# A change to a kernel

A Trainium2 kernel in Tile. Each change is traced through the code before it is run; then its result is given, and at the end why.

## The inputs

From the reference program:

~~~python
D_MODEL = 1024
BATCH = 1
SEQ = 256
DEPTH = 2
MIX_WIDTH = 2 * D_MODEL
HEAD_DIM = 128
HGRN_WIDTH = MIX_WIDTH // 2
NSA_WIDTH = MIX_WIDTH - HGRN_WIDTH
HGRN_HEADS = HGRN_WIDTH // HEAD_DIM
NSA_HEADS = NSA_WIDTH // HEAD_DIM
NSA_KV_GROUPS = 2
NSA_HEADS_PER_GROUP = NSA_HEADS // NSA_KV_GROUPS
KV_WIDTH = NSA_KV_GROUPS * HEAD_DIM
N_BRANCHES = 3
HGRN_CHUNK = 64
CMP_BLOCK = 32
CMP_STRIDE = 16
SEL_BLOCK = 64
N_SELECT = 16
WINDOW = 512
Q_BLOCK = 128
ROPE_THETA = 500000.0
ROT_DIM = HEAD_DIM // 4
NORM_EPS = 1e-6
FORCE_SCORE = 1e4
IN_SPLITS = (HGRN_WIDTH, HGRN_WIDTH, HGRN_WIDTH, HGRN_WIDTH,
             NSA_WIDTH, KV_WIDTH, KV_WIDTH, KV_WIDTH, KV_WIDTH, KV_WIDTH, KV_WIDTH,
             NSA_HEADS * N_BRANCHES, NSA_WIDTH)
IN_COLS = sum(IN_SPLITS)
kernel_name = "hgrn2_nsa_parallel_hybrid"
_drawn_inputs = setup_inputs
def setup_inputs(seed: int = 0) -> dict:
    key = jax.random.key(seed)
    k = jax.random.split(key, 16)
    def nrm(kk, shape, scale):
        return jax.random.normal(kk, shape, jnp.float32) * scale
    L, D = CMP_BLOCK, HEAD_DIM
    return {
        "x": nrm(k[0], (BATCH, SEQ, D_MODEL), 1.0),
        "pre_norm": 1.0 + nrm(k[1], (DEPTH, D_MODEL), 0.02),
        "post_norm": 1.0 + nrm(k[2], (DEPTH, D_MODEL), 0.02),
        "w_in": nrm(k[3], (DEPTH, D_MODEL, IN_COLS), D_MODEL ** -0.5),
        "hgrn_lb_logits": nrm(k[4], (DEPTH, HGRN_WIDTH), 0.5),
        "hgrn_out_norm": 1.0 + nrm(k[5], (DEPTH, HEAD_DIM), 0.02),
        "cmp_pos_k": nrm(k[6], (DEPTH, L, D), 0.1),
        "cmp_w1_k": nrm(k[7], (DEPTH, L * D, D), (L * D) ** -0.5),
        "cmp_b1_k": nrm(k[8], (DEPTH, D), 0.01),
        "cmp_w2_k": nrm(k[9], (DEPTH, D, D), D ** -0.5),
        "cmp_pos_v": nrm(k[10], (DEPTH, L, D), 0.1),
        "cmp_w1_v": nrm(k[11], (DEPTH, L * D, D), (L * D) ** -0.5),
        "cmp_b1_v": nrm(k[12], (DEPTH, D), 0.01),
        "cmp_w2_v": nrm(k[13], (DEPTH, D, D), D ** -0.5),
        "w_out": nrm(k[14], (DEPTH, MIX_WIDTH, D_MODEL), MIX_WIDTH ** -0.5),
    }
def setup_inputs(seed=0):
    import zlib
    import numpy as np
    out = dict(_drawn_inputs(seed))
    spreads = {}
    factors = {'cmp_pos_k': 8.0, 'cmp_b1_k': 64.0, 'cmp_b1_v': 8.0}
    for name, (base, spread) in spreads.items():
        noise = np.random.default_rng([zlib.crc32(name.encode()), seed]).standard_normal(out[name].shape)
        drawn = base * np.exp(spread * noise) if base else spread * noise
        out[name] = __import__('jax').numpy.asarray(drawn.astype(out[name].dtype))
    for name, factor in factors.items():
        out[name] = (out[name] * factor).astype(out[name].dtype)
    return out
~~~

## The kernel

This version passes the check below. Parts that the changes do not touch are left out, as marked.

~~~python
import heapq
import numpy as np
from contextlib import ExitStack
import concourse.bass as bass
import concourse.tile as tile
import concourse.bacc as bacc
from concourse import mybir
from concourse.bass_utils import run_bass_kernel_spmd
F32 = mybir.dt.float32
F32R = mybir.dt.float32r
U8 = mybir.dt.uint8
BF = mybir.dt.bfloat16
AF = mybir.ActivationFunctionType
OP = mybir.AluOpType
AX = mybir.AxisListType
D = 1024
T = 256
DEPTH = 2
HD = 128
NH = 8
G = 2
KT = D // 128
NT = T // 128
NCMP = 15
RH = 16
EPS = 1e-6
NEG = -1e30
C_HQ, C_HF, C_HI, C_HZ, C_NQ = 0, 1024, 2048, 3072, 4096
C_KC, C_KS, C_KW, C_NG, C_NZ = 5120, 5632, 6144, 6656, 6680
SCALE = HD ** -0.5
LEVELS = (1, 2, 4, 8, 16, 32)
CTW = 544
SAFE = 1e-35
UW = 1072
RING = 8
LAG = 6.0
CS = (0.0, 3.0)
CP = (2.0, 3.0)
# ... lines 39 to 41 left out
LQ = 4.0
LK = 8.0
LH = 10.0
PW = 7.0
PS = 48.0
def shape_tables():
    def rope(pos, scale):
        inv = np.float32(500000.0) ** (np.float32(-2.0) * np.arange(RH, dtype=np.float32) / np.float32(32))
        ang = pos.astype(np.float32)[:, None] * inv.astype(np.float32)[None, :]
        c = np.cos(ang.astype(np.float64)).astype(np.float32)
        s = np.sin(ang.astype(np.float64)).astype(np.float32)
        return np.concatenate([c, c, -s, s], axis=1) * np.float32(scale)
    t = np.arange(T)
    j = np.arange(128)
    parts = [np.eye(128, dtype=np.float32)]
    for scale in (SCALE, 1.0):
        r = rope(t, scale)
        parts.append(r[:128])
        parts.append(r[128:])
    e = 16 * np.arange(NCMP) + 31
    rc = np.zeros((128, 64), np.float32)
    rc[:NCMP] = rope(e, 1.0)
    parts.append(rc)
    for a in range(NT):
        cm = np.where(e[None, :] <= (a * 128 + j)[:, None], 0.0, NEG)
        parts.append(np.concatenate([cm, np.full((128, 1), NEG / 10)], axis=1).astype(np.float32))
    sel = np.zeros((128, 2, 30), np.float32)
    for part in range(2):
        for a in range(2):
# ... lines 71 to 73 left out
            sel[34 * part + 32 + a, a, :] = 1.0
    parts.append(sel.reshape(128, 60))
    f = np.concatenate(parts, axis=1).astype(np.float32)
    f = np.ascontiguousarray(np.pad(f, ((0, 0), (0, CTW - f.shape[1]))))
    causal = np.where(j[None, :] <= j[:, None], 0.0, NEG).astype(np.float32)
# ... lines 79 to 81 left out
    for b in LEVELS:
        tt = np.concatenate([np.arange(x + b, x + 2 * b) for x in range(0, 128, 2 * b)])
        ms.append((j[:, None] // (2 * b) == tt[None, :] // (2 * b)) & (j[:, None] % (2 * b) < b))
    m = np.ascontiguousarray(np.concatenate(ms, axis=1).astype(np.float32))
    return f, f2, m
def build(ctx, tc, A, out):
    nc = tc.nc
    V, S, P = nc.vector, nc.scalar, nc.tensor
    cp = ctx.enter_context(tc.tile_pool(name="cp", bufs=1))
    wp = ctx.enter_context(tc.tile_pool(name="wp", bufs=1))
    sp = ctx.enter_context(tc.tile_pool(name="sp", bufs=2))
    pp = ctx.enter_context(tc.tile_pool(name="pp", bufs=1, space=bass.MemoryType.PSUM))
    def bank(tag, bufs):
        return pp.tile([128, 512], F32, name="ps_" + tag, tag=tag, bufs=bufs)
    def mmb():
        return bank("mm", 3)
    def sb_():
        return bank("s", 2)
    def tb():
        return bank("t", 2)
    def ob():
        return bank("o", 1)
    clock, heap, count = [0.0], [], [0]
    def later(lag, fn, ch):
        heapq.heappush(heap, (clock[0] + lag, count[0], ch, fn))
        count[0] += 1
    def tick(us):
        clock[0] += us
        while heap and heap[0][0] <= clock[0]:
            heapq.heappop(heap)[3]()
    def flush(*chs):
        while any(h[2] in chs for h in heap):
            due = min(h for h in heap if h[2] in chs)
            heap.remove(due)
            heapq.heapify(heap)
            due[3]()
    def quad(a, g, dt):
        return wp.tile([128, 4, 128], dt, name="q%d%d" % (a, g), tag="q%d%d" % (a, g), bufs=1)
    def slot(tag, dt=F32):
        return wp.tile([128, 1088 if tag in ("N0", "N1") else 1024], dt, name="s" + tag, tag=tag, bufs=1)
    def small(shape, nm, bufs=2):
        return sp.tile(shape, F32, name=nm, tag=nm, bufs=bufs)
    dp = ctx.enter_context(tc.tile_pool(name="dp", bufs=1, space=bass.MemoryType.DRAM))
    xs = dp.tile([T, D], F32, name="xs")
    def load_x(l, tiles=range(NT), parts=1):
        src = A["x"][0] if l == 0 else xs
        r = []
        n = D // parts
        for a in tiles:
            t = slot("B%d" % (2 + a))[:, :D]
            for q in range(parts):
                nc.sync.dma_start(out=t[:, q * n:(q + 1) * n], in_=src[a * 128:(a + 1) * 128, q * n:(q + 1) * n])
            r.append(t)
        return r
    def load_bc(tag, src, l):
        g = slot(tag)[:, :D]
        nc.sync.dma_start(out=g, in_=src[l:l + 1, :].to_broadcast([128, D]))
        return [g[:, 0:512], g[:, 512:1024]]
    def in_group(l, c0, n):
        w = A["w_in"][l].rearrange("(k p) n -> p k n", p=128)
        return [(w[:, 2 * u:2 * u + 2, c0:c0 + n], (2, n)) for u in range(KT // 2)]
    def in_pairs(l, c0):
        w = A["w_in"][l].rearrange("(k p) n -> p k n", p=128)
        return [(w[:, 4 * u:4 * u + 4, c0 + 256 * h:c0 + 256 * h + 256], (4, 256)) for h in range(2) for u in range(2)]
    def cmp_units(l, nm):
        w = A[nm][l].rearrange("(a r d) o -> d r a o", a=2, r=16)
        return [(w[:, 4 * u:4 * u + 4], (4, 2, 128)) for u in range(4)]
    def out_units(l):
        w = A["w_out"][l].rearrange("(k p) n -> p k n", p=128)
        return [(w[:, k, :], (D,)) for k in range(2 * KT)]
    plan = []
    for l in range(DEPTH):
        plan += in_group(l, C_NQ, 512) + in_group(l, C_NQ + 512, 512)
        plan += in_pairs(l, C_HF) + in_pairs(l, C_HF + 512)
# ... lines 156 to 162 left out
    class Ring:
        def __init__(self):
            self.made, self.taken, self.used = [], 0, 0
            self.split, self.lag = [], 0.0
        def convert(self, n):
            while len(self.split) < n:
                raw, hi, lo, shaped = self.made[len(self.split)]
                S.copy(out=hi, in_=raw)
                V.tensor_tensor(out=lo, in0=raw, in1=hi.bitcast(F32), op=OP.subtract)
                self.split.append((shaped(hi), shaped(lo)))
        def fill(self, n=RING):
            while len(self.made) < min(len(plan), self.used + n):
# ... lines 175 to 177 left out
                raw = wp.tile([128, UW], F32, name="raw", tag="raw", bufs=3)[:, :w]
                hi = wp.tile([128, UW], F32R, name="whi", tag="whi", bufs=RING)[:, :w]
                lo = wp.tile([128, UW], F32R, name="wlo", tag="wlo", bufs=RING)[:, :w]
                def shaped(t, dims=dims):
                    if len(dims) == 3:
                        return t.rearrange("p (a b c) -> p a b c", a=dims[0], b=dims[1])
                    if len(dims) == 2:
                        return t.rearrange("p (a b) -> p a b", a=dims[0])
                    return t
                if len(dims) == 3:
                    for a in range(dims[1]):
                        nc.sync.dma_start(out=shaped(raw)[:, :, a, :], in_=src[:, :, a, :])
                else:
                    nc.sync.dma_start(out=shaped(raw), in_=src)
                self.made.append((raw, hi, lo, shaped))
                if self.lag:
                    later(self.lag, lambda n=len(self.made): self.convert(n), "w")
                else:
                    self.convert(len(self.made))
        def take(self, n):
            self.convert(self.taken + n)
            r = self.split[self.taken:self.taken + n]
            assert len(r) == n
            self.taken += n
            return r
        def done(self, n):
            self.used += n
            self.fill()
    ct = cp.tile([128, CTW], F32, name="ct")
# ... lines 207 to 212 left out
    cm3 = cp.tile([128, 384], BF, name="cm3")
    posh = cp.tile([128, 128], F32R, name="posh")
    posl = cp.tile([128, 128], F32R, name="posl")
    colT = cp.tile([128, 32], F32, name="colT")
    lb = cp.tile([128, 2, NH], F32, name="lb")
    w2 = cp.tile([128, 2, 128], F32, name="w2")
    eps_t = cp.tile([128, 1], F32, name="eps_t")
    eps_w = cp.tile([128, 1], F32, name="eps_w")
    pat = cp.tile([128, 1024], U8, name="pat")
    mask64 = cp.tile([128, 128], U8, name="mask64")
    fl = cp.tile([128, DEPTH * 2], F32, name="fl")
    act3 = cp.tile([128, G, 96], F32, name="act3")
    pcs = cp.tile([128, 4, 96], F32, name="pcs")
    ATt = cp.tile([128, 2048], F32, name="ATt")
    AT = [ATt[:, 1024 * i:1024 * (i + 1)].rearrange("p (x t) -> p x t", x=8) for i in range(2)]
    kTh = cp.tile([128, G, 528], F32R, name="kTh")
    kTl = cp.tile([128, G, 528], F32R, name="kTl")
    def consts():
        nc.sync.dma_start(out=ct, in_=A["ct"])
    def consts2():
        rows = sp.tile([128, 128], F32, name="rows", tag="st", bufs=2)
        prow = sp.tile([128, 128], F32, name="prow", tag="st", bufs=2)
        m2 = sp.tile([128, 256], F32, name="m2", tag="st", bufs=2)
# ... lines 236 to 253 left out
        V.tensor_copy(out=posh, in_=ps[:, 0:128])
        V.tensor_tensor(out=posl, in0=ps[:, 0:128], in1=posh.bitcast(F32), op=OP.subtract)
        V.tensor_copy(out=colT, in_=ps[:, 128:160])
        V.tensor_copy(out=mask64, in_=m2[:, 128:256])
        V.tensor_copy(out=cm3[:, 128:256], in_=m2[:, 0:128])
        lower_bound()
    def lower_bound():
# ... lines 261 to 264 left out
        V.tensor_tensor(out=m, in0=z0, in1=z1, op=OP.max)
        V.tensor_tensor(out=e[:, 0, :], in0=z0, in1=m, op=OP.subtract)
        V.tensor_tensor(out=e[:, 1, :], in0=z1, in1=m, op=OP.subtract)
        S.activation(out=e, in_=e, func=AF.Exp)
        V.tensor_tensor(out=s, in0=e[:, 0, :], in1=e[:, 1, :], op=OP.add)
        V.reciprocal(out=s, in_=s)
        V.tensor_tensor(out=e, in0=e, in1=s[:, None, :].to_broadcast([128, 2, NH]), op=OP.mult)
        V.tensor_tensor(out=s, in0=e[:, 0, :], in1=e[:, 1, :], op=OP.add)
        V.tensor_tensor(out=s, in0=s, in1=e[:, 0, :], op=OP.subtract)
        V.tensor_scalar(out=lb[:, 0, :], in0=s, scalar1=0.0, scalar2=None, op0=OP.max)
        V.tensor_scalar(out=lb[:, 1, :], in0=lb[:, 0, :], scalar1=-1.0, scalar2=1.0, op0=OP.mult, op1=OP.add)
    Hhi = cp.tile([128, NT, KT, 128], F32R, name="Hhi")
    Hlo = cp.tile([128, NT, KT, 128], F32R, name="Hlo")
    N = [None, None]
    qlo = cp.tile([128, NT, NH, 128], F32R, name="qlo")
    Qh, OT = {}, {}
    vhi = cp.tile([128, NT, 2, T], F32R, name="vhi")
    vlo = cp.tile([128, NT, 2, T], F32R, name="vlo")
    vcs = cp.tile([128, G, HD], F32R, name="vcs")
    gt = cp.tile([128, NT, NH, 3], F32, name="gt")
    def rstd_of(ss, n, width, nm):
        r = small([128, width], nm)
        S.activation(out=r, in_=ss, func=AF.Sqrt, bias=eps_t, scale=1.0 / n)
        V.reciprocal(out=r, in_=r)
        return r
    def norm_in(xa, a, gpre, tag, lag):
        h = slot(tag)[:, :D]
        ss = small([128, 2], "ss")
        for q in range(2):
            S.activation(out=h[:, q * 512:(q + 1) * 512], in_=xa[:, q * 512:(q + 1) * 512], func=AF.Square,
                         accum_out=ss[:, q:q + 1])
        V.tensor_tensor(out=ss[:, 0:1], in0=ss[:, 0:1], in1=ss[:, 1:2], op=OP.add)
        r = rstd_of(ss[:, 0:1], D, 1, "r1")
        for q in range(2):
            V.scalar_tensor_tensor(out=h[:, q * 512:(q + 1) * 512], in0=xa[:, q * 512:(q + 1) * 512], scalar=r,
                                   in1=gpre[q], op0=OP.mult, op1=OP.mult)
        def turn_h():
            for q in range(2):
                ps = tb()
                for k in range(4):
                    P.transpose(out=ps[:, k * 128:(k + 1) * 128],
                                in_=h[:, (4 * q + k) * 128:(4 * q + k + 1) * 128], identity=ident)
                hi = Hhi[:, a, 4 * q:4 * q + 4, :].rearrange("p k t -> p (k t)")
                lo = Hlo[:, a, 4 * q:4 * q + 4, :].rearrange("p k t -> p (k t)")
                S.copy(out=hi, in_=ps)
                V.tensor_tensor(out=lo, in0=ps, in1=hi.bitcast(F32), op=OP.subtract)
        if lag:
            later(lag, turn_h, "n")
        else:
            turn_h()
    def mm_a(ps, un, u, a, c, n):
        for i in range(2):
            k = 2 * u + i
            hh, hl = Hhi[:, a, k, :], Hlo[:, a, k, :]
            wh, wl = (t[:, i, c:c + n] for t in un)
            P.matmul(out=ps, lhsT=hh, rhs=wh, start=k == 0, stop=False)
            P.matmul(out=ps, lhsT=hh, rhs=wl, start=False, stop=False)
            P.matmul(out=ps, lhsT=hl, rhs=wh, start=False, stop=k == KT - 1)
        tick(6 * n / 2400.0)
    def mm_b(ps, un, u, c):
        for i in range(4):
            k = 4 * u + i
            hh, hl = Hhi[:, :, k, :], Hlo[:, :, k, :]
            wh, wl = (t[:, i, c:c + 128] for t in un)
            P.matmul(out=ps, lhsT=wh, rhs=hh, start=k == 0, stop=False)
            P.matmul(out=ps, lhsT=wh, rhs=hl, start=False, stop=False)
            P.matmul(out=ps, lhsT=wl, rhs=hh, start=False, stop=k == KT - 1)
            if i % 2:
                tick(6 * 256 / 2400.0)
    def rope(dst, src, tab, n, scale, rows=128):
        t = small([128, n, 32], "rt%d" % n)[:rows]
        S.activation(out=dst[:, :, 32:], in_=src[:, :, 32:], func=AF.Copy, scale=scale)
        c = tab[:rows, None, 0:32].to_broadcast([rows, n, 32])
        s0 = tab[:rows, None, 32:48].to_broadcast([rows, n, 16])
        s1 = tab[:rows, None, 48:64].to_broadcast([rows, n, 16])
        V.tensor_tensor(out=t, in0=src[:, :, 0:32], in1=c, op=OP.mult)
        V.tensor_tensor(out=dst[:, :, 0:16], in0=src[:, :, 16:32], in1=s0, op=OP.mult)
        V.tensor_tensor(out=dst[:, :, 16:32], in0=src[:, :, 0:16], in1=s1, op=OP.mult)
        V.tensor_tensor(out=dst[:, :, 0:32], in0=dst[:, :, 0:32], in1=t, op=OP.add)
    def a_pair(ring, evac, lag):
        units, ps = [], {}
        for n in range(8 + lag):
            for a, i in ((0, n), (1, n - lag)):
                if not 0 <= i < 8:
                    continue
                if a == 0:
# ... lines 351 to 359 left out
    def b_group(ring, evac):
        for hp in range(2):
            un = ring.take(2)
            ps = mmb()
            for i in range(2):
                for u in range(2):
                    mm_b(ps[:, i * 256:(i + 1) * 256], un[u], u, i * 128)
                    if i:
                        ring.done(1)
            evac(hp, ps)
    def nq_evac(a, g, ps):
        st = sp.tile([128, 4, 128], F32, name="st", tag="st", bufs=2)
        rope(st, ps.rearrange("p (h d) -> p h d", h=4), rope_q[a], 4, SCALE)
        def turn_q():
            tp = tb()
            for h in range(4):
                P.transpose(out=tp[:, h * 128:(h + 1) * 128], in_=st[:, h, :], identity=ident)
            Qh[a, g] = quad(a, g, F32R)
            hi = Qh[a, g].rearrange("p h t -> p (h t)")
            lo = qlo[:, a, 4 * g:4 * g + 4, :].rearrange("p h t -> p (h t)")
            S.copy(out=hi, in_=tp)
            V.tensor_tensor(out=lo, in0=tp, in1=hi.bitcast(F32), op=OP.subtract)
        later(LQ, turn_q, "q")
    def nz(ring):
        for g in range(2):
            held = []
            def evac(hp, ps):
                held.append(ps)
                if hp == 0:
                    return
                flush("a%d" % g)
                for i in range(2):
                    z = small([128, 512], "st")
                    S.activation(out=z, in_=held[i], func=AF.Silu)
                    for a in range(NT):
                        ov = OT[a, g][:, 2 * i:2 * i + 2, :]
                        V.tensor_tensor(out=ov, in0=z.rearrange("p (h a t) -> p h a t", h=2, a=2)[:, :, a], in1=ov,
                                        op=OP.mult)
                if g:
                    S.activation(out=eps_w, in_=z[:, 0:1], func=AF.Sqrt, bias=eps_t, scale=0.0)
            b_group(ring, evac)
    def nsplit():
        for a in range(NT):
            for g in range(2):
                zv = OT[a, g]
                hi, lo = Hhi[:, a, 4 * g:4 * g + 4, :], Hlo[:, a, 4 * g:4 * g + 4, :]
                S.copy(out=hi, in_=zv)
                V.tensor_tensor(out=lo, in0=zv, in1=hi.bitcast(F32), op=OP.subtract)
    def kcvc(l, ring):
        kcs = []
        def evac(i, ps):
            KC = slot("N%d" % i, F32R).rearrange("p (r c) -> p r c", c=68)
            src = ps.rearrange("p (g m r) -> p g m r", g=2, r=16)
            hi = KC[:, :, 0:32].rearrange("p r (g m) -> p g m r", g=2)
            lo = KC[:, :, 34:66].rearrange("p r (g m) -> p g m r", g=2)
            for g in range(G):
                S.copy(out=hi[:, g], in_=src[:, g])
                V.tensor_tensor(out=lo[:, g], in0=src[:, g], in1=hi[:, g].bitcast(F32), op=OP.subtract)
            for c0, p_ in ((32, posh), (66, posl)):
                pv = p_[:, (2 * i + l) * 32:(2 * i + l + 1) * 32].rearrange("p (a r) -> p r a", a=2)
                V.tensor_copy(out=KC[:, :, c0:c0 + 2], in_=pv.bitcast(F32))
            kcs.append(KC)
        b_group(ring, evac)
        return kcs
    def compress(l, i, ring, KC):
        un = ring.take(4)
        yp = sb_()
        for r in range(16):
            wh, wl = (t[:, r % 4].rearrange("p a o -> p (a o)") for t in un[r // 4])
            P.matmul(out=yp[0:68, 0:256], lhsT=KC[:, r, :], rhs=wh, start=r == 0, stop=False)
            P.matmul(out=yp[0:68, 0:256], lhsT=KC[:, r, :], rhs=wl, start=False, stop=r == 15)
            if r % 4 == 3:
                ring.done(1)
# ... lines 433 to 435 left out
        S.copy(out=ys[0:68], in_=yp[0:68, 0:256])
        def sums():
            y1 = tb()
            for a in range(2):
                P.matmul(out=y1[:, 0:30], lhsT=ys[0:68, a * 128:(a + 1) * 128], rhs=sel[0:68, a, :],
                         start=a == 0, stop=a == 1)
            S.activation(out=act, in_=y1[:, 0:30], func=AF.Silu, bias=colT[:, 2 * i + l:2 * i + l + 1])
            if i:
                S.activation(out=eps_w, in_=act[:, 0:1], func=AF.Exp, scale=0.0)
                a3 = act3.rearrange("p g (c n) -> p g c n", c=3)
                S.copy(out=a3[:, :, :, 0:NCMP], in_=act.rearrange("p (g n) -> p g n", g=2)[:, :, None, :]
                       .to_broadcast([128, 2, 3, NCMP]))
            later(L2[i], second, "c")
        def second():
            y2 = tb()
            n = 96 if i else NCMP
            for g in range(G):
                lhs = act3[:, g, :] if i else act[:, g * 15:(g + 1) * 15]
                P.matmul(out=y2[0:n, g * 128:(g + 1) * 128], lhsT=lhs, rhs=w2[:, i, :], start=True, stop=True)
            y2v = y2[0:n, 0:256].rearrange("p (g d) -> p g d", g=2)
            if i:
# ... lines 457 to 459 left out
            kst = sp.tile([128, 2, 128], F32, name="kst", tag="st", bufs=2)
            rope(kst[0:NCMP], y2v, rope_c, 2, 1.0, NCMP)
            def third():
                tp = tb()
                for g in range(G):
                    P.transpose(out=tp[:, g * 128:g * 128 + NCMP], in_=kst[0:NCMP, g, :],
                                identity=ident[0:NCMP, 0:NCMP])
                split_k(256, NCMP, tp.rearrange("p (g n) -> p g n", g=4)[:, 0:2, 0:NCMP])
            later(L3, third, "c")
        later(L1[i], sums, "c")
    def split_k(o, n, src):
        S.copy(out=kTh[:, :, o:o + n], in_=src)
        V.tensor_tensor(out=kTl[:, :, o:o + n], in0=src, in1=kTh[:, :, o:o + n].bitcast(F32), op=OP.subtract)
    KOFF = ((128, 0), (272, 400))
    def keys(a, br, ps):
        kst = sp.tile([128, 2, 128], F32, name="kst", tag="st", bufs=2)
        rope(kst, ps.rearrange("p (g d) -> p g d", g=2), rope_k[a], 2, 1.0)
        def turn_k():
            tp = tb()
            for g in range(G):
                P.transpose(out=tp[:, g * 128:(g + 1) * 128], in_=kst[:, g, :], identity=ident)
            o = KOFF[br][a]
            split_k(o, 128, tp[:, 0:256].rearrange("p (g t) -> p g t", g=2))
        later(LK, turn_k, "k")
    def vals(a, br, ps):
        hi, lo = vhi[:, a, br, :], vlo[:, a, br, :]
        S.copy(out=hi, in_=ps)
        V.tensor_tensor(out=lo, in0=ps, in1=hi.bitcast(F32), op=OP.subtract)
    def kv_s(ring):
        un = ring.take(4)
        for a in range(NT):
            ps = mmb()
            for u in range(4):
                mm_a(ps, un[u], u, a, 0, 512)
                if a:
                    ring.done(1)
            keys(a, 0, ps[:, 0:256])
            vals(a, 0, ps[:, 256:512])
    def kv_w(ring):
        un = ring.take(4)
        for a in range(NT):
# ... lines 501 to 509 left out
            vals(a, 1, ps[:, 0:256])
            S.activation(out=gt[:, a].rearrange("p h b -> p (h b)"), in_=ps[:, 256:280], func=AF.Sigmoid)
    def attend(a, g):
        nk = a + 1
# ... lines 514 to 519 left out
        def scores(i):
            if i % per == 0:
                tag = (("N2",), ("N3", "B4"), ("B2",), ("B3", "B4"))[2 * g + a][i // per]
                box["P"] = slot(tag).rearrange("p (i b t) -> p i b t", i=per, b=2)
            Pm.append(box["P"][:, i % per])
            ps = sb_()
            qh, ql = Qh[a, g][:, i, :], qlo[:, a, 4 * g + i, :]
            def qk(out, k0, k1):
                P.matmul(out=out, lhsT=qh, rhs=kTh[:, g, k0:k1], start=True, stop=False)
                P.matmul(out=out, lhsT=qh, rhs=kTl[:, g, k0:k1], start=False, stop=False)
                P.matmul(out=out, lhsT=ql, rhs=kTh[:, g, k0:k1], start=False, stop=True)
            if a == 0:
                qk(ps[:, 0:272], 128, 400)
                sb = [ps[:, 0:128], ps[:, 144:272]]
                mk = [cm3[:, 128:256]] * 2
                cm = ps[:, 128:144]
            else:
                flush("k")
                qk(ps[:, 0:272], 0, 272)
# ... lines 539 to 542 left out
                cm = ps[:, 256:272]
            V.tensor_tensor(out=pc[:, i, :], in0=cm, in1=cmask[a], op=OP.add)
            for b in range(2):
                V.tensor_tensor_reduce(out=sb[b], in0=sb[b], in1=mk[b], scale=-1.0, scalar=3e38, op0=OP.add,
                                       op1=OP.min, accum_out=nm[:, i, b:b + 1])
            for b in range(2):
                S.activation(out=Pm[i][:, b, :], in_=sb[b], func=AF.Exp, bias=nm[:, i, b:b + 1], scale=-1.0,
                             accum_out=sm[:, i, 1 + b:2 + b])
        def cmp_exp():
            m = small([128, 4], "cm")
            V.tensor_reduce(out=m, in_=pc, axis=AX.X, op=OP.max)
            V.tensor_tensor(out=pc, in0=pc, in1=m[:, :, None].to_broadcast([128, 4, 16]), op=OP.subtract)
            S.activation(out=pc, in_=pc, func=AF.Exp)
        def coefs():
            V.tensor_reduce(out=sm[:, :, 0], in_=pc, axis=AX.X, op=OP.add)
            V.tensor_scalar(out=sm, in0=sm, scalar1=1e-30, scalar2=None, op0=OP.max)
            V.reciprocal(out=sm, in_=sm)
            V.tensor_tensor(out=sm, in0=sm, in1=gt[:, a, 4 * g:4 * g + 4, :], op=OP.mult)
            V.tensor_tensor(out=pc, in0=pc, in1=sm[:, :, 0:1].to_broadcast([128, 4, 16]), op=OP.mult)
# ... lines 562 to 569 left out
        def turn_c():
            box["pcT"] = sp.tile([128, 512], F32R, name="pcT", tag="st", bufs=2)
            tp = tb()
            for h in range(4):
                P.transpose(out=tp[0:96, h * 128:(h + 1) * 128], in_=pcs[:, h, :], identity=ident)
            S.copy(out=box["pcT"][0:96], in_=tp[0:96])
        def turn_p(turn, hp, k):
            PT = slot("%s%d" % ("NB"[g], turn % 2), F32R)[:, 0:1024].rearrange("p (x y) -> p x y", x=2)
            kp = nk - 1 - k
            tp = tb()
            for b in range(2):
                c = (kp if b == 0 else k) * 128
                for i in range(2):
                    P.transpose(out=tp[:, (b * 2 + i) * 128:(b * 2 + i + 1) * 128],
                                in_=Pm[2 * hp + i][:, b, c:c + 128], identity=ident)
            S.copy(out=PT[:, 0, :], in_=tp)
            V.tensor_tensor(out=PT[:, 1, :], in0=tp, in1=PT[:, 0, :].bitcast(F32), op=OP.subtract)
            PTs[hp, k] = PT
        def values(hp, k):
# ... lines 589 to 592 left out
            PT = PTs.pop((hp, k))
            if k == 0:
                P.matmul(out=oh, lhsT=vcs[0:96, g, :], rhs=box["pcT"][0:96, hp * 256:(hp + 1) * 256],
                         start=True, stop=False)
            for b in range(2):
                ph, pl = (PT[:, z, b * 256:(b + 1) * 256] for z in range(2))
                vh, vl = (t[:, k, b, g * 128:(g + 1) * 128] for t in (vhi, vlo))
                P.matmul(out=oh, lhsT=vh, rhs=ph, start=False, stop=False)
                P.matmul(out=oh, lhsT=vh, rhs=pl, start=False, stop=False)
                P.matmul(out=oh, lhsT=vl, rhs=ph, start=False, stop=(k == nk - 1 and b == 1))
            if (hp, k) == (1, nk - 1):
                OT[a, g] = quad(a, g, F32)
                S.copy(out=OT[a, g], in_=box["o"].rearrange("p (h t) -> p h t", h=4))
        soft = [lambda i=i: scores(i) for i in range(4)] + [cmp_exp, coefs]
        steps = [(hp, k) for hp in range(2) for k in range(nk)]
        late = [lambda: turn_p(0, *steps[0]), turn_c]
        for n, st in enumerate(steps):
            if n + 1 < len(steps):
                late.append(lambda m=n + 1: turn_p(m, *steps[m]))
            late.append(lambda m=n: values(*steps[m]))
        return soft, late
    def attention(wait, span):
# ... lines 615 to 617 left out
        for a, g in order + [(None, None)]:
            soft, late = attend(a, g) if a is not None else ([], [])
            ch = "a%d" % g if g is not None else None
            n = max(len(soft), len(prev))
            for i in range(n):
                if i < len(soft):
                    seq.append((1.0 if prev else 1.6, ch, soft[i]))
                if i < len(prev):
                    seq.append((1.0,) + prev[i])
            prev = [(ch, f) for f in late]
        step = span / sum(w for w, ch, f in seq)
# ... lines 629 to 631 left out
    HT = (("A0", "A1", "A2", "A3"), ("B0", "B1", "B2", "B3"))
    def hgrn_fk(l, c, ring, F, K, scaled):
        def evac(hp, ps):
            s = slice(hp * 512, hp * 512 + 512)
            S.activation(out=F[:, s], in_=ps, func=AF.Sigmoid)
            S.activation(out=K[:, s], in_=ps, func=AF.Sigmoid, scale=-1.0)
            if l > 0:
                for i in range(2):
                    h = 4 * c + 2 * hp + i
                    s1 = slice(hp * 512 + i * 256, hp * 512 + (i + 1) * 256)
                    S.activation(out=F[:, s1], in_=F[:, s1], func=AF.Identity, scale=lb[:, 1, h:h + 1],
                                 bias=lb[:, 0, h:h + 1])
                    if scaled:
                        V.tensor_scalar(out=K[:, s1], in0=K[:, s1], scalar1=lb[:, 1, h:h + 1], scalar2=None,
                                        op0=OP.mult)
        b_group(ring, evac)
    def hgrn_fast(l, c, ring):
        F, C, K, Q = (slot(t)[:, 0:1024] for t in HT[c])
        hgrn_fk(l, c, ring, F, K, False)
        fs = small([128, 8, 2, 2], "fs")
        ce = small([128, 8, 2, 2], "ce")
# ... lines 653 to 673 left out
        def forward():
            V.tensor_copy(out=fs.rearrange("p u x y -> p (u x y)"), in_=Fb[:, :, 0])
            V.memset(Fb[:, :, 0:1], 0.0)
            V.tensor_tensor_scan(out=C, data0=F, data1=pat, initial=0.0, op0=OP.mult, op1=OP.add)
        def ends():
            V.tensor_copy(out=ce.rearrange("p u x y -> p (u x y)"), in_=Cb[:, :, 31])
# ... lines 680 to 686 left out
            V.tensor_scalar(out=rc, in0=gc, scalar1=SAFE, scalar2=None, op0=OP.max)
            V.reciprocal(out=rc, in_=rc)
            okb = ok[:, :, None].to_broadcast([128, 8, 2])
            V.tensor_tensor(out=km[:, :, :, 1], in0=rc[:, 1], in1=okb, op=OP.mult)
# ... lines 691 to 697 left out
        def backward():
            V.tensor_tensor_scan(out=Q[:, 0:1023][:, ::-1], data0=F[:, 1:1024][:, ::-1],
                                 data1=K1[:, 1:1024][:, ::-1], initial=kf[:, 31:32], op0=OP.mult, op1=OP.add)
        def scale():
            V.tensor_tensor(out=K, in0=K, in1=Q, op=OP.mult)
        def refs():
            V.tensor_copy(out=base[:, :, :, 0], in_=fs[:, :, :, 0])
            V.tensor_tensor(out=base[:, :, :, 1], in0=fs[:, :, :, 0], in1=gc[:, 0], op=OP.mult)
            V.tensor_tensor(out=p64, in0=base[:, :, :, 1], in1=ce[:, :, :, 1], op=OP.mult)
            V.tensor_copy(out=mx[:, :, 0, :], in_=b4[:, :, 1, 0, :])
            V.tensor_tensor(out=mx[:, :, 1, :], in0=b4[:, :, 1, 1, :],
                            in1=p4[:, :, 1, 0:1].to_broadcast([128, 4, 2]), op=OP.mult)
            V.tensor_tensor(out=kx[:, :, 0], in0=c4[:, :, 0, 0, 1], in1=p4[:, :, 0, 1], op=OP.mult)
            V.tensor_copy(out=kx[:, :, 1], in_=c4[:, :, 0, 1, 1])
        def lower_keys():
            K4 = K.rearrange("p (h a x t) -> p h a x t", h=4, a=2, x=2)
            V.tensor_tensor(out=k64.rearrange("p (u t) -> p u t", u=8),
                            in0=K.rearrange("p (u x t) -> p u x t", u=8, x=2)[:, :, 0, :],
                            in1=ce[:, :, 0, 1:2].to_broadcast([128, 8, 64]), op=OP.mult)
            V.tensor_tensor(out=kxt.rearrange("p (h x t) -> p h x t", h=4, x=2), in0=K4[:, :, 0],
                            in1=kx[:, :, :, None].to_broadcast([128, 4, 2, 64]), op=OP.mult)
        for i, f in enumerate((forward, ends, backward, scale, refs, lower_keys)):
            later(CS[c] + CP[c] * i, f, "p%d" % c)
        def rest():
            flush("p%d" % c)
            def q_evac(hp, ps):
                s = slice(hp * 512, hp * 512 + 512)
                V.tensor_tensor(out=Q[:, s], in0=ps, in1=C[:, s], op=OP.mult)
# ... lines 726 to 728 left out
            V.tensor_tensor(out=q64.rearrange("p (u y t) -> p u y t", u=8, y=2),
                            in0=Q.rearrange("p (u x y t) -> p u x y t", u=8, x=2, y=2)[:, :, 1],
                            in1=base[:, :, 1, :, None].to_broadcast([128, 8, 2, 32]), op=OP.mult)
            V.tensor_tensor(out=qx.rearrange("p (h b t) -> p h b t", h=4, b=4),
                            in0=Q5[:, :, 1].rearrange("p h x y t -> p h (x y) t"),
                            in1=mx.rearrange("p h x y -> p h (x y)")[:, :, :, None].to_broadcast([128, 4, 4, 32]),
                            op=OP.mult)
            V.tensor_tensor(out=Qh[:, :, 0, :], in0=Qh[:, :, 0, :], in1=rf[:, :, None].to_broadcast([128, 16, 32]),
                            op=OP.mult)
            def block(hp):
                ps = sb_()
                for i in range(4):
                    b = 4 * hp + i
                    P.matmul(out=ps[:, i * 128:(i + 1) * 128], lhsT=K[:, b * 128:(b + 1) * 128],
                             rhs=Q[:, b * 128:(b + 1) * 128], start=True, stop=True)
                V.copy_predicated(out=AT[c][:, 4 * hp:4 * hp + 4, :],
                                  mask=mask64[:, None, :].to_broadcast([128, 4, 128]),
                                  data=ps.rearrange("p (i t) -> p i t", i=4))
            def level64():
                ps = sb_()
                for b in range(8):
                    P.matmul(out=ps[0:64, b * 64:(b + 1) * 64], lhsT=k64[:, b * 64:(b + 1) * 64],
                             rhs=q64[:, b * 64:(b + 1) * 64], start=True, stop=True)
                S.copy(out=AT[c][0:64, :, 64:128], in_=ps[0:64].rearrange("p (u t) -> p u t", u=8))
            for i, f in enumerate((lambda: block(0), lambda: block(1), level64, lambda: cross(kxt, qx, 128, c))):
                later(LH + 1.5 * i, f, "h%d" % c)
        return rest
    AXs = [None]
    def cross(kt, qt, st, c):
        ps = sb_()
        for i in range(4):
            P.matmul(out=ps[:, i * 128:(i + 1) * 128], lhsT=kt[:, i * st:i * st + 128],
                     rhs=qt[:, i * st:i * st + 128], start=True, stop=True)
        if c == 0:
            AXs[0] = slot("A3")
        S.copy(out=AXs[0][:, c * 512:(c + 1) * 512], in_=ps)
    def hgrn_general(l, c, ring, lm):
        Pf, qd, KS, QP = (slot(t)[:, 0:1024] for t in HT[c])
        hgrn_fk(l, c, ring, Pf, KS, True)
        def rest():
            def q_evac(hp, ps):
                s = slice(hp * 512, hp * 512 + 512)
                S.copy(out=qd[:, s], in_=ps)
                V.tensor_tensor(out=QP[:, s], in0=ps, in1=Pf[:, s], op=OP.mult)
            b_group(ring, q_evac)
            for hp in range(2):
                ps = sb_()
                for i in range(4):
                    b = 4 * hp + i
                    P.matmul(out=ps[:, i * 128:(i + 1) * 128], lhsT=KS[:, b * 128:(b + 1) * 128],
                             rhs=qd[:, b * 128:(b + 1) * 128], start=True, stop=True)
                V.tensor_tensor(out=AT[c][:, 4 * hp:4 * hp + 4, :], in0=ps.rearrange("p (i t) -> p i t", i=4),
                                in1=ident[:, None, :].to_broadcast([128, 4, 128]), op=OP.mult)
            for li, B in enumerate(LEVELS + (64,)):
                ps = sb_()
                nb = 64 // B
                qv = QP.rearrange("p (x two b) -> p x two b", two=2, b=B)
                kv_ = KS.rearrange("p (x two b) -> p x two b", two=2, b=B)
                pv = Pf.rearrange("p (x two b) -> p x two b", two=2, b=B)[:, :, :, 0:1]
                ms = 64 if B == 64 else 128
                for b in range(8):
                    P.matmul(out=ps[0:ms, b * 64:(b + 1) * 64].rearrange("p (x b) -> p x b", b=B),
                             lhsT=KS[:, b * 128:b * 128 + ms], rhs=qv[:, b * nb:(b + 1) * nb, 1, :],
                             start=True, stop=True)
                av = AT[c].rearrange("p x (n two b) -> p x n two b", two=2, b=B)[:, :, :, 1, :]
                pv4 = ps.rearrange("p (x n b) -> p x n b", x=8, b=B)
                if B == 64:
                    V.tensor_copy(out=av[0:64], in_=pv4[0:64])
                else:
                    mk = lm[:, li * 64:(li + 1) * 64].rearrange("p (n b) -> p n b", b=B)
                    V.copy_predicated(out=av, mask=mk[:, None].to_broadcast([128, 8, nb, B]), data=pv4)
                n = 1024 // (2 * B)
                V.tensor_tensor(out=qv[:, :, 1, :], in0=qv[:, :, 1, :], in1=pv[:, :, 0, :].to_broadcast([128, n, B]),
                                op=OP.mult)
                V.tensor_tensor(out=kv_[:, :, 0, :], in0=kv_[:, :, 0, :], in1=pv[:, :, 1, :].to_broadcast([128, n, B]),
                                op=OP.mult)
                if B < 64:
                    V.tensor_tensor(out=pv[:, :, 0, :], in0=pv[:, :, 0, :], in1=pv[:, :, 1, :], op=OP.mult)
            cross(KS, QP[:, 128:], 256, c)
        return rest
    def hgrn_o(l, vi):
        ax = AXs[0].rearrange("p (c i t) -> p c i t", c=2, i=4)
        ss = small([128, NT, 8], "hss")
        sq = slot("A2")
        def mix(a, c):
            o = sb_()
            for i in range(4):
                os_ = o[:, i * 128:(i + 1) * 128]
                h = 4 * c + i
                vs = slice(h * 128, (h + 1) * 128)
                if a:
                    P.matmul(out=os_, lhsT=ax[:, c, i, :], rhs=vi[0][:, vs], start=True, stop=False)
                P.matmul(out=os_, lhsT=AT[c][:, 2 * i + a, :], rhs=vi[a][:, vs], start=a == 0, stop=True)
            ov = AT[c].rearrange("p (i x) t -> p i x t", x=2)[:, :, a, :]
            S.copy(out=ov, in_=o.rearrange("p (i t) -> p i t", i=4))
            for i in range(4):
                S.activation(out=sq[:, i * 128:(i + 1) * 128], in_=ov[:, i, :], func=AF.Square,
                             accum_out=ss[:, a, 4 * c + i:4 * c + i + 1])
        def norm():
            r = small([128, NT, 8], "hr")
            S.activation(out=r, in_=ss, func=AF.Sqrt, bias=eps_t, scale=1.0 / HD)
            V.reciprocal(out=r, in_=r)
            rs[0] = r
        rs = [None]
        for n, (a, c) in enumerate(((0, 0), (0, 1), (1, 0), (1, 1))):
            later(3.0 + 1.5 * n, lambda a=a, c=c: mix(a, c), "o")
        later(9.5, norm, "o")
        return rs
    def hi(ring):
        flush("h0", "h1")
        vi = [slot("A0"), slot("A1")]
        def evac(a, g, ps):
            S.copy(out=vi[a][:, g * 512:(g + 1) * 512], in_=ps)
        a_pair(ring, evac, 3)
        return vi
    def hz(l, ring, rs):
        held = {}
        def evac(a, c, ps):
            held[a, c] = ps
            if c == 0:
                return
            flush("o", "a0")
            N[a] = [slot("N%d" % (2 * a + i), F32R)[:, 0:1024].rearrange("p (k t) -> p k t", k=NH) for i in range(2)]
            zg = slot("A2")
            for c in range(2):
                S.activation(out=zg[:, c * 512:(c + 1) * 512], in_=held[a, c], func=AF.Silu)
            for c in range(2):
                og = sp.tile([128, 4, 128], F32, name="og", tag="st", bufs=2)
                for i in range(4):
                    V.scalar_tensor_tensor(out=og[:, i, :], in0=AT[c][:, 2 * i + a, :],
                                           scalar=rs[0][:, a, 4 * c + i:4 * c + i + 1],
                                           in1=zg[:, (4 * c + i) * 128:(4 * c + i + 1) * 128],
                                           op0=OP.mult, op1=OP.mult)
                later(2.5 + 1.5 * c, lambda c=c, og=og: turn_o(a, c, og), "u")
        def turn_o(a, c, og):
            tp = tb()
            for i in range(4):
                P.transpose(out=tp[:, i * 128:(i + 1) * 128], in_=og[:, i, :], identity=ident)
            hi_, lo_ = (t[:, 4 * c:4 * c + 4, :].rearrange("p k t -> p (k t)") for t in N[a])
            gn = colT[:, 4 + l:5 + l]
            S.activation(out=hi_, in_=tp, func=AF.Copy, scale=gn)
            V.scalar_tensor_tensor(out=lo_, in0=tp, scalar=gn, in1=hi_.bitcast(F32), op0=OP.mult, op1=OP.subtract)
        a_pair(ring, evac, 8)
    def mm_o(ps, hi, lo, un, c, first, last):
        c0, n = c
        wh, wl = (t[:, c0:c0 + n] for t in un)
        P.matmul(out=ps, lhsT=hi, rhs=wh, start=first, stop=False)
        P.matmul(out=ps, lhsT=hi, rhs=wl, start=False, stop=False)
        P.matmul(out=ps, lhsT=lo, rhs=wh, start=False, stop=last)
        tick(3 * n / 2400.0)
    HALF = ((0, 512), (512, 512))
    LAST = ((0, 512), (512, 256), (768, 256))
    def finish(l, a, y, xa, gpost, gpre, parts):
        last = l == DEPTH - 1
        yn = slot("A%d" % (2 * a))[:, :D]
        sq = small([128, 512], "st")
        ss = small([128, 3], "yss")
        n = len(parts)
        for i, (c0, w) in enumerate(parts):
            S.activation(out=sq[:, 0:w], in_=y[i], func=AF.Square, accum_out=ss[:, i:i + 1])
            if i == 1:
                V.tensor_tensor(out=ss[:, 0:1], in0=ss[:, 0:1], in1=ss[:, 1:2], op=OP.add)
            V.tensor_tensor(out=yn[:, c0:c0 + w], in0=y[i], in1=gpost[:, c0:c0 + w], op=OP.mult)
        if n == 3:
            V.tensor_tensor(out=ss[:, 0:1], in0=ss[:, 0:1], in1=ss[:, 2:3], op=OP.add)
        r = rstd_of(ss[:, 0:1], D, 1, "r1")
        for c0, w in parts:
            s = slice(c0, c0 + w)
            V.scalar_tensor_tensor(out=xa[:, s], in0=yn[:, s], scalar=r, in1=xa[:, s], op0=OP.mult, op1=OP.add)
            dst = out[0] if last else xs
            nc.sync.dma_start(out=dst[a * 128:(a + 1) * 128, s], in_=xa[:, s])
        if not last:
            norm_in(xa, a, gpre, "A%d" % (2 * a + 1), 8.0 if a == 0 else 0)
    def out_proj(l, ring):
        xr = load_x(l)
        gpost = slot("B1")[:, :D]
        nc.sync.dma_start(out=gpost, in_=A["post_norm"][l:l + 1, :].to_broadcast([128, D]))
        gpre = load_bc("B0", A["pre_norm"], l + 1) if l + 1 < DEPTH else None
        y = [[mmb(), mmb()], [mmb(), ob()]]
        parts = [HALF, HALF]
        if l == DEPTH - 1:
            parts[1] = LAST
            tail = sb_()
            y[1] = [y[1][0], y[1][1][:, 0:256], tail[:, 0:256]]
        for k in range(8):
            un = ring.take(1)[0]
            for a in range(NT):
                for c, p in enumerate(parts[a]):
                    mm_o(y[a][c], N[a][0][:, k, :], N[a][1][:, k, :], un, p, k == 0, False)
            ring.done(1)
        un = ring.take(8)
        for a in range(NT):
            if a == 0 or l == DEPTH - 1:
                order = [(k, c) for c in range(len(parts[a])) for k in range(8)]
            else:
                order = [(k, c) for k in range(8) for c in range(2)]
            for k, c in order:
                mm_o(y[a][c], Hhi[:, a, k, :], Hlo[:, a, k, :], un[k], parts[a][c], False, k == 7)
                if a == 1 and c == len(parts[a]) - 1:
                    ring.done(1)
            finish(l, a, y[a], xr[a], gpost, gpre, parts[a])
    def layers(general):
        ring = Ring()
        lm = None
        if not general:
            V.memset(eps_t, EPS)
            S.activation(out=eps_w, in_=eps_t, func=AF.Sqrt)
        grow = slot("B0")[0:1, :D]
        ones = slot("B4")[0:1, 0:128]
        V.memset(ones, 1.0)
        nc.sync.dma_start(out=grow, in_=A["pre_norm"][0:1, :])
        xr = load_x(0, (0,), 2)
        gpre = [mmb(), mmb()]
        for q in range(2):
            P.matmul(out=gpre[q], lhsT=ones, rhs=grow[:, q * 512:(q + 1) * 512], start=True, stop=True)
        if general:
            lf = slot("B1")[:, 0:384]
            lm = pat[:, 0:384]
            nc.sync.dma_start(out=lf, in_=A["lm"])
            V.tensor_copy(out=lm, in_=lf)
        else:
            consts()
        ring.fill(2)
        norm_in(xr[0], 0, gpre, "A1", 0)
        xr += load_x(0, (1,), 1)
        ring.fill(4)
        norm_in(xr[1], 1, gpre, "A3", 0)
        ring.fill()
        ring.lag = LAG
        if not general:
            consts2()
        for l in range(DEPTH):
            a_pair(ring, nq_evac, 8 if l else 4)
            rests = []
            for c in range(2):
                if general:
                    rests.append(hgrn_general(l, c, ring, lm))
                else:
                    if l and c == 0:
                        nc.gpsimd.memset(ATt, 0.0)
                    rests.append(hgrn_fast(l, c, ring))
            for i, nm in enumerate(("cmp_w2_k", "cmp_w2_v")):
                nc.sync.dma_start(out=w2[:, i, :], in_=A[nm][l])
            kcs = kcvc(l, ring)
            kv_w(ring)
            compress(l, 0, ring, kcs[0])
            kv_s(ring)
            compress(l, 1, ring, kcs[1])
            flush("q")
            attention(PW, PS)
            for c in range(2):
                rests[c]()
            vi = hi(ring)
            rs = hgrn_o(l, vi)
            hz(l, ring, rs)
            nz(ring)
            flush("a0", "a1", "o", "u")
            if l == DEPTH - 1 and not general:
                decide()
            nsplit()
            out_proj(l, ring)
            flush("n")
    fi = cp.tile([1, 1], mybir.dt.int32, name="fi")
    def decide():
        fm = small([128, 1], "fm", 1)
        f1 = small([1, 1], "f1", 1)
        V.tensor_reduce(out=fm, in_=fl, axis=AX.X, op=OP.min)
        ps = tb()
        P.transpose(out=ps[0:1, 0:128], in_=fm, identity=ident)
        V.tensor_reduce(out=f1, in_=ps[0:1, 0:128], axis=AX.X, op=OP.min)
        V.tensor_scalar(out=fi, in0=f1, scalar1=SAFE, scalar2=None, op0=OP.is_lt)
    layers(False)
    v = nc.values_load(fi[0:1, 0:1], min_val=0, max_val=1,
                       skip_runtime_bounds_check_because="a comparison gives 0 or 1")
    with tc.If(v > 0, preferred_fallthrough_block=False):
        layers(True)
_INS = ["x", "pre_norm", "post_norm", "w_in", "hgrn_lb_logits", "hgrn_out_norm", "cmp_pos_k", "cmp_w1_k", "cmp_b1_k",
        "cmp_w2_k", "cmp_pos_v", "cmp_w1_v", "cmp_b1_v", "cmp_w2_v", "w_out"]
def kernel(**inputs):
    nc = bacc.Bacc("TRN2", target_bir_lowering=False, num_devices=1)
    arrays = {n: np.ascontiguousarray(inputs[n]) for n in _INS}
    arrays["ct"], arrays["ct2"], arrays["lm"] = shape_tables()
    A = {n: nc.dram_tensor("in_" + n, a.shape, mybir.dt.from_np(a.dtype), kind="ExternalInput").ap()
         for n, a in arrays.items()}
    out = nc.dram_tensor("out_x", (1, T, D), F32, kind="ExternalOutput").ap()
    with tile.TileContext(nc) as tc, ExitStack() as ctx:
        build(ctx, tc, A, out)
    r = run_bass_kernel_spmd(nc, [{"in_" + n: a for n, a in arrays.items()}], core_ids=[0])
    return r.results[0]["out_x"]
~~~

## The check

Each version is built for the chip and then run in the instruction-level simulator with its race detector on. The run must end, and the outputs must be finite and agree with the reference within bounds. A version can fail by a data race, a semaphore race, a deadlock, NaN or inf, wrong values, a read of memory that it has not written, or a refusal by the build. The simulator fills memory that was never written with NaN and refuses most reads of bytes that still belong to an earlier tile. Tile gives a tile its slot at its first write; tiles of one tag take their slots in the order in which the code first writes them, while other ready work may be reordered; a deadlock over slots is found when the kernel is built.

## Change 1, to the kernel above

~~~diff
--- before.py
+++ after.py
@@ -886,12 +886,13 @@
         n = len(parts)
         for i, (c0, w) in enumerate(parts):
             S.activation(out=sq[:, 0:w], in_=y[i], func=AF.Square, accum_out=ss[:, i:i + 1])
-            if i == 1:
-                V.tensor_tensor(out=ss[:, 0:1], in0=ss[:, 0:1], in1=ss[:, 1:2], op=OP.add)
+            if i:
+                V.tensor_tensor(out=ss[:, 0:1], in0=ss[:, 0:1], in1=ss[:, i:i + 1], op=OP.add)
+            if i == n - 1:
+                r = small([128, 1], "r1")
+                S.activation(out=r, in_=ss[:, 0:1], func=AF.Sqrt, bias=eps_t, scale=1.0 / D)
             V.tensor_tensor(out=yn[:, c0:c0 + w], in0=y[i], in1=gpost[:, c0:c0 + w], op=OP.mult)
-        if n == 3:
-            V.tensor_tensor(out=ss[:, 0:1], in0=ss[:, 0:1], in1=ss[:, 2:3], op=OP.add)
-        r = rstd_of(ss[:, 0:1], D, 1, "r1")
+        V.reciprocal(out=r, in_=r)
         for c0, w in parts:
             s = slice(c0, c0 + w)
             V.scalar_tensor_tensor(out=xa[:, s], in0=yn[:, s], scalar=r, in1=xa[:, s], op0=OP.mult, op1=OP.add)
@@ -926,6 +927,8 @@
                 mm_o(y[a][c], Hhi[:, a, k, :], Hlo[:, a, k, :], un[k], parts[a][c], False, k == 7)
                 if a == 1 and c == len(parts[a]) - 1:
                     ring.done(1)
+            if a == 1 and l == DEPTH - 1:
+                return lambda: finish(l, a, y[a], xr[a], gpost, gpre, parts[a])
             finish(l, a, y[a], xr[a], gpost, gpre, parts[a])
     def layers(general):
         ring = Ring()
@@ -986,8 +989,9 @@
             if l == DEPTH - 1 and not general:
                 decide()
             nsplit()
-            out_proj(l, ring)
+            last = out_proj(l, ring)
             flush("n")
+        return last
     fi = cp.tile([1, 1], mybir.dt.int32, name="fi")
     def decide():
         fm = small([128, 1], "fm", 1)
@@ -997,11 +1001,13 @@
         P.transpose(out=ps[0:1, 0:128], in_=fm, identity=ident)
         V.tensor_reduce(out=f1, in_=ps[0:1, 0:128], axis=AX.X, op=OP.min)
         V.tensor_scalar(out=fi, in0=f1, scalar1=SAFE, scalar2=None, op0=OP.is_lt)
-    layers(False)
+    last = layers(False)
     v = nc.values_load(fi[0:1, 0:1], min_val=0, max_val=1,
                        skip_runtime_bounds_check_because="a comparison gives 0 or 1")
-    with tc.If(v > 0, preferred_fallthrough_block=False):
-        layers(True)
+    with tc.If(v < 1, preferred_fallthrough_block=False) as cond:
+        last()
+    with cond.Else():
+        layers(True)()
 _INS = ["x", "pre_norm", "post_norm", "w_in", "hgrn_lb_logits", "hgrn_out_norm", "cmp_pos_k", "cmp_w1_k", "cmp_b1_k",
         "cmp_w2_k", "cmp_pos_v", "cmp_w1_v", "cmp_b1_v", "cmp_w2_v", "w_out"]
 def kernel(**inputs):
~~~

### Trace

1. The diff, hunk by hunk.
 - `finish`, sums: the add of squares now runs for every `i > 0` on `ss[:, i:i + 1]`. `r` (tag "r1") and its Sqrt move inside the loop at `i == n - 1`, and the reciprocal follows the loop.
 - `out_proj`: for `a == 1` of the last layer, `finish` is returned as a lambda instead of being traced. It carries `y[1]` (PSUM tags mm, o, s), `xr[1]` (B3), and `gpost` (B1).
 - `layers`: keeps `last = out_proj(...)` and returns it.
 - `build`: the branch becomes `v < 1` with `last()` in its body and `layers(True)()` in the Else. The body allocates tags A2, st, yss and r1.

2. The sums are taken by hand.
 - With HALF, n = 2. At i = 0, the Square fills ss0 and yn columns 0:512 are written. At i = 1, the Square fills ss1, then ss0 += ss1, then `i == n - 1` holds and the Sqrt reads ss0.
 - With LAST, n = 3. At i = 1, ss0 += ss1. At i = 2, ss0 += ss2 with slice 2:3, and then the Sqrt runs.
 - Widths 512, 256, 256 cover all 1024 columns, and each addend has been written by its own `accum_out`. The totals equal the old ones.

3. Is the new root the same function? `rstd_of(ss, D, 1, "r1")` used `scale=1.0 / n` with n = D and `bias=eps_t`. The inlined line has `scale=1.0 / D` and the same bias. `n` in `finish` is the part count, but the new line names D, so no mix-up arises. The reciprocal in place on `r` matches the helper.

4. Neighbours on the engines. On ScalarE, the Sqrt follows the last Square and reads ss0 after a VectorE add. That is a cross-engine dependency, and Tile records it from the access to `ss`. On VectorE, the last `yn` product now stands between the add and the reciprocal, and it touches only `yn`, `y[i]` and `gpost`. The reciprocal waits for the Sqrt through `r`. `y[i]` is read by ScalarE (Square) and VectorE (product) in the same bank, which the Trainium skill's PSUM page lists as a collision if simultaneous. The pair existed before on the same tile, and Tile serializes two engines' accesses to one bank within a tensor.

5. Does the lambda see the right names? `a` is `out_proj`'s loop variable, and the function returns at a = 1, so it stays 1. `l` is the argument, 1. `parts[1]` is LAST and `y[1]` has three pieces. `gpre` is None, and `finish` reads it only under `if not last`. At l = 0 the test fails and `finish` is traced at once, so `norm_in` for layer 1 still comes before `flush("n")`. `layers` overwrites the None of l = 0 with the lambda of l = 1, so both calls have something callable.

6. Is anything after the loop skipped by the early return? At a = 1 the loop is on its last trip, and every `ring.done(1)` stands inside the inner loop. With LAST, c = 2 for k = 0..7 gives eight calls before the return. No ring unit is left unaccounted for.

7. Matmuls against the deferred read: all of `y[1]` is finished with `stop` at k == 7 before the return. No new tile with tags mm, o or s is requested between that and `last()`: `flush("n")` has nothing due in the last layer, since `norm_in` is not called. `decide()` used a "t" bank and came earlier. So `y[1]`, `xr[1]` and `gpost` are still live when the body reads them.

8. Could stale heap entries fire inside the body? `finish` calls no `tick`. Left "w" closures call `convert(n)`, which does nothing once `split` is long enough, because `take` already converted through the last unit. In the Else they are equally empty.

9. The body's slots: `yn` takes A2, one buffer. The earlier A2 holder is `zg` of `hz`, whose readers are the `og` products, traced before `flush("u")` ends. Tile 0's `yn` was A0, a different tag. "st", "yss" and "r1" have two buffers each, and their older tiles are fully read before the conditional. The body can allocate all four.

10. Condition and coverage. `fi` is 1 when the minimum is below SAFE. Formerly `v > 0` ran the general path; now `v < 1` runs `last()` and otherwise the general path runs. With v in {0, 1} these are complementary. With v = 0, rows 0:128 of `out` are written before the branch and rows 128:256 in the body. With v = 1, the Else writes all 256 rows, because the second lambda is called at once. `cond.Else()` directly follows its If.

11. Does the Else need anything computed only in the body? It uses `eps_t`, `ct`, `colT`, `lb` and `posh`, all written by the fast path before the branch. `xr`, `gpost` and `y` are made anew in `layers(True)`. `xs` is rewritten by the general layer 0 before its layer 1 loads it.

12. Slots across the two branches: can the Else obtain B1, B3, "o" and the third "mm"? Their earlier holders, `gpost`, `xr[1]`, `y[1][1]` and `y[1][0]`, have their last accesses in the If body. The general path takes B1 early (`lf = slot("B1")`), so a release deferred past the whole conditional would stop the build. A release follows all of a tile's accessors, and the last accessors are traced inside the body, before the Else. No printed line adds an accessor later. That supports a release by the end of the body, though how the builder places it across branches is not printed. This remains the main risk.

13. At run time only one branch executes, so the body's reads cannot overlap the Else's writes into the same bytes. Matmuls and DMAs issued before the branch are ordered to either branch by Tile's tracked accesses.

14. Left out in part are `attend`, `attention`, `fill`, `hgrn_fast`, `consts2` and `a_pair`. The change does not edit them, and the steps above lean only on their printed lines.

15. Weighing: the arithmetic is equal, the closure is bound correctly, and the branches are complementary. The riskiest new access is the body's read of `y[1]`, with its slots reused in the Else; it is closed by `with cond.Else():` standing after the body that holds the last accessors. A pass is the forecast, with a slot deadlock at build time as the leading alternative.

Verdict before the run: it passes the check (chance of passing: 72 in 100).

### Result

The version deadlocked.

~~~text
DeadlockException: Deadlock detected!
Tile sB1_6163 (needed by I-6164, InstDMACopy from kernel.py::950) is waiting for a slot of tag 'B1' of pool 'wp' (bufs=1); all of that tag's slots are held by sB1_5808.
Tile sB3_6202 (needed by I-6203, InstDMACopy from kernel.py::133) is waiting for a slot of tag 'B3' of pool 'wp' (bufs=1); all of that tag's slots are held by sB3_5806.
Tile ps_mm_6264 (needed by I-6265, InstMatmult from kernel.py::320) is waiting for a slot of tag 'mm' of pool 'pp' (bufs=3); all of that tag's slots are held by ps_mm_5812, ps_mm_6159, ps_mm_6160.
Tile whi_6311 (needed by I-6360, InstTensorCopy from kernel.py::170) is waiting for a slot of tag 'whi' (without tag= or offset=, a tile's tag is its name) of pool 'wp' (bufs=8); all of that tag's slots are held by whi_6167, whi_6173, whi_6205, whi_6211, whi_6241, whi_6247, whi_6253, whi_6259.
Tile raw_6375 (needed by I-6378, InstDMACopy from kernel.py::191) is waiting for a slot of tag 'raw' (without tag= or offset=, a tile's tag is its name) of pool 'wp' (bufs=3); all of that tag's slots are held by raw_6310, raw_6334, raw_6350.
If the tiles on a line above must be live at the same time, raise bufs= for their tag or give some of them another tag.
  line 1020, in kernel: with tile.TileContext(nc) as tc, ExitStack() as ctx:
~~~

## Trying a fix

Step 12 named this deferred release: sB1_5808 is `gpost`, sB3_5806 is `xr[1]`, and ps_mm_5812 is `y[1][0]`. All stay held when the Else's I-6164, I-6203 and I-6265 want B1, B3 and a third mm bank. The whi and raw lines follow. Closing the first If before another If permits their release.

~~~diff
--- before.py
+++ after.py
@@ -1005,7 +1005,7 @@
     v = nc.values_load(fi[0:1, 0:1], min_val=0, max_val=1,
                        skip_runtime_bounds_check_because="a comparison gives 0 or 1")
-    with tc.If(v < 1, preferred_fallthrough_block=False) as cond:
+    with tc.If(v < 1, preferred_fallthrough_block=False):
         last()
-    with cond.Else():
+    with tc.If(v > 0, preferred_fallthrough_block=False):
         layers(True)()
 _INS = ["x", "pre_norm", "post_norm", "w_in", "hgrn_lb_logits", "hgrn_out_norm", "cmp_pos_k", "cmp_w1_k", "cmp_b1_k",
~~~

The first If now closes after the last accessors of `gpost`, `xr[1]` and `y[1]`, so their releases can stand between the two blocks and the general path can take B1, B3, mm, s and o. The tests are complementary for v in {0, 1}, and `last()` stays deferred. No slot is added. The remaining risk is waits in the second block on work of a skipped first block, or a release placed elsewhere; a pass is likelier. Chance of passing: 84 in 100.

The patched version passed the check.

The run confirms that separate Ifs let the build find slots and that outputs agree; it was not run on a chip. It does not print where the releases stand. The patch cures the fault and keeps the deferred `last()` and the early root. It gives up the single If/Else: the flag is now tested in two consecutive conditionals, with `v < 1` and `v > 0`.

## Why change 1 failed

The rule that decides the case is that a tile allocated before a conditional and last accessed in its If body still holds its slot when the Else asks for it. It comes from the deadlock message and fits the passing run, in which the conditional ended between the two. Before the change, `finish` was traced before `tc.If`, so no outer tile with a tag that the general path allocates again had its last access in a branch.

On a chip. The build stops while the instructions are being ordered, so no program exists and nothing reaches a chip.

The trace in hindsight. Step 12 went wrong. It named the right tags and the right outcome, then closed on "That supports a release by the end of the body", assuming that tracing order frees slots for the sibling branch. A release follows all accessors, but nothing printed puts it inside the body, and an If is scheduled as one unit. Step 15 repeats this: `with cond.Else():` was called the closing line, though it orders no release.

The printed code showed the exposure: `slot` gives bufs=1, `lf = slot("B1")[:, 0:384]` and `load_x(0, (1,), 1)` need B1 and B3 early in `layers(True)`, and the holders' last readers all stand inside `last()`. Step 13's argument that only one branch runs concerns run time and cannot help slots handed out at build. The patched version keeps that exclusion through its two opposite tests.

The arithmetic and closure findings of steps 2, 3, 5 and 6 hold on recount.

To carry over. When a change moves a tile's last access into one branch of a Tile If/Else, check whether the sibling branch needs a slot of that tag; with no spare buffer, the slot may still be held.
